# A change to a kernel

A Trainium2 kernel in raw Bass. Each change is traced through the code before it is run; then its result is given, and at the end why.

## The inputs

From the reference program:

~~~python
D_MODEL = 1024
BATCH = 1
SEQ = 512
DEPTH = 2
HEAD_DIM = 64
N_HEADS = D_MODEL // HEAD_DIM
N_MIXERS = 4
GROUP_HEADS = N_HEADS // N_MIXERS
GROUP_WIDTH = GROUP_HEADS * HEAD_DIM
D_FF = 4 * D_MODEL
NORM_EPS = 1e-6
Q_BLOCK = 128
NEG_INF = -1e30
FORCE = 1e30
TINY = 1e-30
N_BUCKETS = 32
MAX_DISTANCE = 128
N_BIAS_HEADS = 3 * GROUP_HEADS
MOBA_BLOCK = 256
MOBA_TOPK = 3
MOBA_Q_CHUNK = 64
NSA_KV_DIM = HEAD_DIM
CMP_LEN = 32
CMP_STRIDE = 16
CMP_HIDDEN = 256
SLC_LEN = 64
SLC_TOPN = 4
WINDOW = 512
DIFF_HALF = HEAD_DIM // 2
SPLIT_SIZES = ((GROUP_WIDTH,) * 3
               + (GROUP_WIDTH,) * 3
               + (GROUP_WIDTH,)
               + (NSA_KV_DIM,) * 6
               + (3 * GROUP_HEADS,)
               + (GROUP_WIDTH,) * 3)
D_IN = sum(SPLIT_SIZES)
D_FF_2 = 2816
D_POOL = 256
POOL_WINDOWS = (2, 4, 8, 16)
POOL_GROUP = D_POOL // len(POOL_WINDOWS)
D_CONV = 256
CONV_WIDTH = 3
NA_HEADS = 8
NA_HEAD_DIM = 64
D_NA = NA_HEADS * NA_HEAD_DIM
def setup_inputs(seed=0):
    out = dict(first_inputs(seed))
    for name, value in second_inputs(seed + 1).items():
        if name != "x":
            out[name + "_2"] = value
    return out
def setup_inputs(seed=0):
    import zlib
    import numpy as np
    out = dict(_drawn_inputs(seed))
    spreads = {}
    factors = {'cmp_pos_k': 23.094,
     'cmp_pos_v': 3.044,
     'diff_lambda': 15.2,
     'pool_scale_2': 3.249,
     'rpb_2': 64.0}
    for name, (base, spread) in spreads.items():
        noise = np.random.default_rng([zlib.crc32(name.encode()), seed]).standard_normal(out[name].shape)
        drawn = base * np.exp(spread * noise) if base else spread * noise
        out[name] = jnp.asarray(drawn.astype(out[name].dtype))
    for name, factor in factors.items():
        out[name] = (out[name] * factor).astype(out[name].dtype)
    return out
~~~

## The kernel

This version passes the check below. Parts that the changes do not touch are left out, as marked.

~~~python
import math
from contextlib import ExitStack
import numpy as np
import concourse.bass as bass
from concourse import mybir
ALU = mybir.AluOpType
ACT = mybir.ActivationFunctionType
AX = mybir.AxisListType
F32 = mybir.dt.float32
F32R = mybir.dt.float32r
P = 128
DEPTH = 2
SEQ = 512
D_MODEL = 1024
NT = SEQ // P
NC = D_MODEL // P
HEAD = 64
HEADS = 4
GROUP = HEADS * HEAD
PAIRS = HEADS // 2
# ... lines 21 to 25 left out
NEG = -1e30
N_BUCKETS, MAX_DISTANCE = 32, 128
CMP_LEN, CMP_STRIDE, CMP_HIDDEN = 32, 16, 256
N_CMP = (SEQ - CMP_LEN) // CMP_STRIDE + 1
CMP_PAD = 32
SLC_LEN, SLC_TOPN = 64, 4
N_SLC = SEQ // SLC_LEN
DIFF_HALF = HEAD // 2
ALPHA = (2.0 * DEPTH) ** 0.25
POOL_WINDOWS = (2, 4, 8, 16)
GRID_W = 64
GRID_H = SEQ // GRID_W
NA_HEADS, NA_PAIRS = 8, 4
NA_COLS = 16
RPB_W = 2 * NA_COLS - 1
RPB_H = 2 * GRID_H - 1
RPB_PAD = 32
RPB_SIZE = NA_HEADS * GRID_H * RPB_W + 2 * RPB_PAD
NA_TILES = ((0, 2), (0, 3), (1, 3), (2, 2))
NA_KEYS = [n * P for _, n in NA_TILES]
NA_REACH = 3 * NA_COLS
# ... lines 47 to 53 left out
SLOTS = 4
# ... lines 55 to 84 left out
(ST_NORM, ST_SB, ST_MB, ST_DF, ST_NSA, ST_NSP, ST_OUT, ST_NORM2, ST_MLP) = (0, 1, 3, 5, 7, 8, 10, 11, 12)
STAGES1 = 13
ST_FINAL = 1 + DEPTH * STAGES1
ST_B2 = ST_FINAL + 1
# ... lines 89 to 95 stand in the diff
for _p in range(1, NA_PAIRS):
    NA_ORDER += [f"v{_p}", f"q{_p}", f"k{_p}", ("s0", "s1", "s4")[_p - 1]]
# ... lines 98 to 101 left out
STATS = 8
# ... lines 103 to 109 left out
def columns(**widths):
    at, out = 0, {}
# ... lines 112 to 115 left out
CONST, CONST_W = columns(ident=P, ones=P, neg_rows=12, head_ones=P, strict=SEQ, cover=N_SLC, past=NT * N_SLC,
                         force=NT * N_SLC, earlier=N_SLC * N_SLC, inv_count=2 * SEQ, mask_inner=NA_REACH, mask_first=NA_EDGE, mask_last=NA_EDGE)
PAR1, PAR1_W = columns(norm_attn=NC, norm_mlp=NC, final_norm=NC, pos=CMP_LEN, subln=1, lam_init=2,
                       lam=4 * DIFF_HALF, w2k=2 * HEAD, w2v=2 * HEAD)
PAR2, PAR2_W = columns(ln_g=3 * NC, ln_b=3 * NC, pool_scale=2, conv=6, pool_w=2 * HEAD)
def emit(nc, x_in, weights, const_in, bucket_in, par1_in, par2_in, table_in, rpb_in, out):
    with ExitStack() as ctx:
        def sb(name, shape, dtype=F32):
            return ctx.enter_context(nc.sbuf_tensor(name, shape, dtype))
        def sem(name):
            return ctx.enter_context(nc.semaphore(name))
        bias_rows = nc.dram_tensor("bias_rows", (12, SEQ + P), F32, kind="Internal").ap()
        bias_scratch = nc.dram_tensor("bias_scratch", (12, P, SEQ + P), F32, kind="Internal").ap()
# ... lines 129 to 136 left out
        par1 = sb("par1", [P, PAR1_W])
        par2 = sb("par2", [P, PAR2_W])
# ... lines 139 to 154 left out
        ident, ones = c("ident"), c("ones")
# ... lines 156 to 175 left out
        raw_size = NA_HEADS * GRID_H * NA_REACH
        assert place[0] + raw_size <= 32 * SEQ
        rpb_raw = big[:, place[0]:place[0] + raw_size].rearrange("p (h r k) -> p h r k", h=NA_HEADS, r=GRID_H)
# ... lines 179 to 198 left out
        def sb_unit(bufs, hh, t):
            at = P * t * (t + 1) // 2
# ... lines 201 to 203 left out
        t5_nsa = side[:, 4:8, :]
        bucket = score[:, :, :].rearrange("p b s -> p (b s)")[0:N_BUCKETS + 1, 0:SEQ + P]
        vec = prob[:, :, :].rearrange("p b s -> p (b s)")[0:12, 0:SEQ + P]
        squares = space[:, 16:16 + NC, :]
# ... lines 208 to 210 left out
        stat = rows[:, 1, :]
# ... lines 212 to 232 left out
        cmp_bias = sb("cmp_bias", [P, NT, HEADS, CMP_PAD])
        cmp_mask = sb("cmp_mask", [P, NT, HEADS, CMP_PAD])
# ... lines 235 to 241 left out
        scp = [bank("score0"), bank("score1")]
        trp = [bank("trans0"), bank("trans1")]
        outp, spare = bank("outp"), bank("spare")
        w_loaded = [sem(f"w_loaded{s}") for s in range(SLOTS)]
        pieces_done = sem("pieces_done")
        evacuated = [sem("evacuated0"), sem("evacuated1")]
        const_rest = sem("const_rest")
        const_loaded, x_loaded, table_loaded = sem("const_loaded"), sem("x_loaded"), sem("table_loaded")
        par_loaded, rpb_loaded = sem("par_loaded"), sem("rpb_loaded")
# ... lines 251 to 258 stand in the diff
        squared, summed, rstd_ready = sem("squared"), sem("summed"), sem("rstd_ready")
        stat_ready, ln_stat_ready = sem("stat_ready"), sem("ln_stat_ready")
        ln_summed, centred, ln_squared, ln_var, ln_rstd, ln_scaled = (
            sem("ln_summed"), sem("centred"), sem("ln_squared"), sem("ln_var"), sem("ln_rstd"), sem("ln_scaled"))
        lam_dots, lam_exps = sem("lam_dots"), sem("lam_exps")
        v_ready = sem("v_ready")
        v_turned, v_copied = sem("v_turned"), sem("v_copied")
        pair_ready = sem("pair_ready")
        bias_ready = sem("bias_ready")
        scores_ready, biased, exped, normed = sem("scores_ready"), sem("biased"), sem("exped"), sem("normed")
        sel_ready = sem("sel_ready")
        transposed, pt_ready, pv_done = sem("transposed"), sem("pt_ready"), sem("pv_done")
        sb_scores, sb_z, sb_log, sb_arg, sb_prob = (sem("sb_scores"), sem("sb_z"), sem("sb_log"), sem("sb_arg"),
                                                    sem("sb_prob"))
        df_weight, df_sq, df_sum, df_rstd = (sem("df_weight"), sem("df_sq"),
                                                        sem("df_sum"), sem("df_rstd"))
        hid_out, hid_turned, low_cleared = sem("hid_out"), sem("hid_turned"), sem("low_cleared")
        ns_turned, blocks_ready, hid_copied, hid_sq, hid_poly, hid_exp, gelu_ready = (
            sem("ns_turned"), sem("blocks_ready"), sem("hid_copied"), sem("hid_sq"),
            sem("hid_poly"), sem("hid_exp"), sem("gelu_ready"))
        cmp_kv, cmp_copied, cmp_scores, cmp_shift, cmp_exp, pc_ready, pc_turned, pc_copied, imp_ready = (
            sem("cmp_kv"), sem("cmp_copied"), sem("cmp_scores"), sem("cmp_shift"), sem("cmp_exp"),
            sem("pc_ready"), sem("pc_turned"), sem("pc_copied"), sem("imp_ready"))
        gate_exp = sem("gate_exp")
        silu_ready = sem("silu_ready")
        pooled, pool_mm = sem("pooled"), sem("pool_mm")
        pair_read = sem("pair_read")
# ... lines 286 to 294 stand in the diff
            eng.wait_ge(const_loaded, 16)
            for s, value in waits:
                eng.wait_ge(s, value)
        def begin(eng, stage):
            settle(eng, *[(end, stage) for end in (pe_end, act_end, dve_end, pool_end)])
        def finish(eng, end):
            eng.drain().then_inc(end, 1)
        @block.sync
        def _(sp):
            first = CONST["neg_rows"][1]
            sp.dma_start(const[:, 0:first], const_in[:, 0:first]).then_inc(const_loaded, 16)
            sp.dma_start(space[:, 0:2 * NT, :].rearrange("p (t h) s -> p t (h s)", t=NT),
                         x_in.rearrange("(t p) d -> p t d", p=P)).then_inc(x_loaded, 16)
            def piece(offset, width, slot, split):
                if split is not None:
                    sp.wait_ge(split_done, split)
                sp.dma_start(wraw[:, slot, 0:width], bass.AP(weights.tensor, offset, [[width, P], [1, width]])
                             ).then_inc(w_loaded[slot], 16)
            size = P * PIECE
# ... lines 314 to 322 stand in the diff
            ffn = []
            for n, r_gu in zip(PARTS2, R_GU):
# ... lines 325 to 327 left out
            with sp.Fori(0, DEPTH) as layer:
                at, rounds = DEPTH * ROUNDS1 * SLOTS * size, ROUND_B2
                for k, w in runs:
                    with sp.Fori(0, k) as r:
# ... lines 332 to 340 left out
        def _(pe):
            def product(slot, rnd, accum, n=NC, hi=opH, lo=opL, ready=None):
                pe.wait_ge(split_done, rnd * SLOTS + slot + 1)
                for k in range(n):
# ... lines 345 to 349 left out
                    mm = pe.matmul(accum[:, :], wL[:, slot, w], hi[:, k, :], start=False, stop=k == n - 1)
                mm.then_inc(pieces_done, 1)
# ... lines 352 to 360 left out
                         (lambda k: (hid_ready, hids + k + 1)) if r == 0 else None)
# ... lines 362 to 368 stand in the diff
                settle(pe, (ln_stat_ready, n + 1))
                pe.matmul(scp[0][:, :], ones, stat, start=True, stop=True).then_inc(ln_summed, 1)
                for k in range(NC):
                    pe.wait_ge(ln_squared, n * NC + k + 1)
                    mm = pe.matmul(scp[1][:, :], ones, squares[:, k, :], start=k == 0, stop=k == NC - 1)
                mm.then_inc(ln_var, 1)
                finish(pe, pe_end)
            def projection(it, rnd, gp, ready=None):
                for j in range(SLOTS):
                    pe.wait_ge(evacuated[j % 2], gp + j // 2)
                    pe.wait_ge(split_done, rnd * SLOTS + j + 1)
                    for k in range(NC):
# ... lines 381 to 386 left out
                        mm = pe.matmul(accum, wL[:, j, w], opH[:, k, :], start=False, stop=k == NC - 1)
                        if k == NC - 1:
                            mm.then_inc(pieces_done, 1)
# ... lines 390 to 392 left out
                for t in range(NT):
                    mm = pe.transpose(spare[:, t * P:(t + 1) * P], vT[:, t * P:(t + 1) * P], ident)
                mm.then_inc(v_turned, 1)
# ... lines 396 to 399 left out
            def turn_probs(m, width, tb):
                if m >= 2:
                    pe.wait_ge(pt_ready, tb + m - 1)
                for j in range(width // P):
                    mm = pe.transpose(trp[m % 2][:, j * P:(j + 1) * P], m_prob[0][:, j * P:(j + 1) * P], ident)
                mm.then_inc(transposed, 1)
            m_prob = [None]
            def apply_values(m, tb, hh, t, width, values, first=True, last=True, extra=None):
# ... lines 408 to 412 left out
                for j in range(n):
                    mm = pe.matmul(o, values(j), probT[:, m % 2, j * P:(j + 1) * P],
                                   start=first and extra is None and j == 0, stop=last and j == n - 1)
                mm.then_inc(pv_done, 1)
            def softmax_maps(mb, nb, tb, maps, fill):
                n = len(maps)
                for i in range(n + LAG + 1):
                    if i < n:
# ... lines 421 to 423 left out
                        pe.matmul(scp[i % 2][:, 0:width], q, k, start=True, stop=True).then_inc(scores_ready, 1)
# ... lines 425 to 473 left out
            def differential(layer, turn, pair, fill):
# ... lines 475 to 479 left out
                for i in range(U + LAG + 1):
                    if i < U:
                        hh, t = units[i]
                        for half in range(2):
                            m = 2 * i + half
                            at = HEAD * hh + DIFF_HALF * half
# ... lines 486 to 502 left out
                pe.wait_ge(df_sq, layer * PAIRS + pair + 1)
                pe.matmul(spare[:, :], c("head_ones"), score[:, 0, :], start=True, stop=True).then_inc(df_sum, 1)
                finish(pe, pe_end)
            def nsa_select(layer):
# ... lines 507 to 541 left out
                for t in range(NT):
                    for pair in range(PAIRS):
                        at = (t * PAIRS + pair) * 2 * CMP_PAD
                        mm = pe.matmul(trp[0][:, at:at + 2 * CMP_PAD], side[:, 4 + pair, t * P:(t + 1) * P],
                                       kc_diag[:, :], start=True, stop=True)
                mm.then_inc(cmp_scores, 1)
                for n, src, to in ((0, pc, trp[1]), (1, pcg, trp[0])):
                    pe.wait_ge(pc_ready, layer * 2 + n + 1)
                    for t in range(NT):
                        mm = pe.transpose(to[:, t * P:(t + 1) * P], src[:, t, :, :].rearrange("p a b -> p (a b)"),
                                          ident)
                    mm.then_inc(pc_turned, 1)
                    if n == 0:
                        pe.wait_ge(pc_copied, layer * 2 + 1)
                        for t in range(NT):
                            mm = pe.matmul(scp[0][:, t * N_SLC:(t + 1) * N_SLC], pcT[:, t * P:(t + 1) * P],
                                           c("cover"), start=True, stop=True)
                        mm.then_inc(imp_ready, 1)
                finish(pe, pe_end)
            def nsa_pair(layer, pair):
                pe.wait_ge(pair_ready, layer * PAIRS + pair + 1)
# ... lines 563 to 575 left out
            def na_piece(layer, n, ready=None):
# ... lines 577 to 579 left out
                for k in range(NC):
# ... lines 581 to 585 left out
                    mm = pe.matmul(accum, wL[:, slot, w], opH[:, k, :], start=False, stop=k == NC - 1)
                    if k == NC - 1:
                        mm.then_inc(pieces_done, 1)
                    if k in (2, 5, NC - 1):
                        yield
            def na_turn_values(layer, pair):
                pe.wait_ge(v_ready, layer * NA_PAIRS + (DEPTH * 6 + pair + 1))
                for t in range(NT):
                    mm = pe.transpose(spare[:, t * P:(t + 1) * P], vT[:, t * P:(t + 1) * P], ident)
                mm.then_inc(v_turned, 1)
            def neighbourhood(layer, ready):
# ... lines 597 to 612 left out
                def turn(u):
                    n = NA_TILES[u % NT][1]
                    for hh in range(2):
# ... lines 616 to 618 left out
                        for j in range(n):
                            mm = pe.transpose(trp[hh][:, j * P:(j + 1) * P],
                                              prob[:, 2 * (u % 2) + hh, j * P:(j + 1) * P], ident)
                        mm.then_inc(transposed, 1)
                def values(u):
# ... lines 624 to 631 left out
                    for j in range(n):
                        for hh in range(2):
                            mm = pe.matmul(outp[HEAD * hh:HEAD * (hh + 1), t * P:(t + 1) * P], v_head(hh, v)(k0 + j),
                                           probT[:, hh, j * P:(j + 1) * P], start=j == 0, stop=j == n - 1)
                            if j == n - 1:
                                mm.then_inc(pv_done, 1)
# ... lines 638 to 656 left out
                for i in range(2):
                    settle(pe, (pooled, layer * 2 + i + 1))
                    for g in range(2):
                        mm = pe.matmul(half_of(scp[i], g)[:, :], half_of(p2("pool_w"), g)[:, i * HEAD:(i + 1) * HEAD],
                                       half_of(side[:, i, :], g), start=True, stop=True)
                    mm.then_inc(pool_mm, 1)
# ... lines 663 to 672 left out
            for k in range(NC):
                if k >= 2:
                    pe.wait_ge(evacuated[k % 2], k // 2)
                for t in range(NT):
                    at = t * D_MODEL + k * P
                    mm = pe.transpose(acc[k % 2][:, t * P:(t + 1) * P], big[:, at:at + P], ident)
                mm.then_inc(x_turned, 1)
            pe.wait_ge(table_loaded, 32)
            pe.matmul(scp[0][0:12, 0:SEQ], tab33[:, :], bucket[:, 0:SEQ], start=True, stop=True)
            pe.matmul(scp[1][0:12, 0:P], tab33[:, :], bucket[:, SEQ:SEQ + P], start=True, stop=True
# ... lines 683 to 691 stand in the diff
                    next(fill, None)
                    begin(pe, stage + (turn + ST_SB))
# ... lines 694 to 697 left out
                with pe.Fori(0, PAIRS) as pair:
                    begin(pe, stage + pair + ST_NSP)
                    nsa_pair(layer, pair)
                with pe.Fori(0, R_OUT) as r:
                    four(layer * ROUNDS1 + r + ROUND_OUT, layer * GPS1 + r * 2 + (GP_SETUP + GP_OUT),
                         ready=op_ready(layer * SPLITS1 + 1))
                finish(pe, pe_end)
                norm(layer * 2 + 1)
                with pe.Fori(0, PARTS1) as part:
                    rounds = layer * ROUNDS1 + part * R_PART1 + ROUND_MLP
                    gps = layer * GPS1 + part * GP_PART1 + (GP_SETUP + GP_MLP)
                    with pe.Fori(0, R_UP) as r:
# ... lines 710 to 716 stand in the diff
                hids = layer * (2 * sum(PARTS2)) + DEPTH * PARTS1 * PART
                ffn(layer * SPLITS2 + (SPLIT_B2 - 1), rounds, gps, hids)
                layer_norm(layer * 3)
                neighbourhood(layer, op_ready(layer * SPLITS2 + SPLIT_B2))
                with pe.Fori(0, R_OUT) as r:
                    four(rounds + r + ROUND_OUT2, gps + r * 2 + GP_OUT2,
                         ready=op_ready(layer * SPLITS2 + (SPLIT_B2 + 1)))
                finish(pe, pe_end)
# ... lines 725 to 728 left out
            for n in range(2 * NT):
# ... lines 730 to 732 left out
                for k in range(NC // 2):
                    mm = pe.transpose(acc[n % 2][:, k * P:(k + 1) * P],
                                      xT[:, half * NC // 2 + k, t * P:(t + 1) * P], ident)
                mm.then_inc(out_turned, 1)
        @block.scalar
        def _(act):
# ... lines 739 to 748 left out
            def norm(n):
                act.wait_ge(summed, n + 1)
                power(rows[:, 0, :], scp[0][:, :], 1.0 / D_MODEL, eps_norm, rstd_ready)
# ... lines 752 to 754 left out
            def layer_norm(n):
                for k in range(NC):
                    act.wait_ge(centred, n * NC + k + 1)
                    act.activation(squares[:, k, :], xT[:, k, :], ACT.Square).then_inc(ln_squared, 1)
# ... lines 759 to 767 left out
            def project1(layer, turn):
# ... lines 769 to 772 left out
                done = layer * (ROUNDS1 * SLOTS) + turn * SLOTS
# ... lines 774 to 865 left out
            def nsa_select(layer):
# ... lines 867 to 876 left out
                copy(rows[0:HEAD, 1, 0:CMP_HIDDEN], scp[0][0:HEAD, 0:CMP_HIDDEN]).then_inc(hid_out, 1)
# ... lines 878 to 890 left out
                for h in range(HEADS):
                    at = slice(h * CMP_PAD, (h + 1) * CMP_PAD)
# ... lines 893 to 908 left out
            def neighbourhood(layer):
                mb = layer * (2 * NA_UNITS) + DEPTH * MAPS1
                tb = layer * (2 * NA_UNITS) + DEPTH * TRS1
                def out_of(n):
# ... lines 913 to 915 left out
                    src, done = acc[n % 2][:, :], evacuated[n % 2]
                    by_row = src.rearrange("p (r c) -> p r c", r=GRID_H)
                    if name[0] == "q":
                        copy(q.rearrange("p (t r c) -> p r t c", r=GRID_H, t=NT),
                             src.rearrange("p (r t c) -> p r t c", r=GRID_H, t=NT), HEAD ** -0.5).then_inc(done, 1)
                    elif name[0] == "k":
                        copy(kk.rearrange("p (c r) -> p r c", r=GRID_H), by_row).then_inc(done, 1)
                    elif name[0] == "v":
                        copy(vT.rearrange("p (c r) -> p r c", r=GRID_H), by_row).then_inc(done, 1)
                        act.drain().then_inc(v_ready, 1)
                    else:
                        copy(side[:, int(name[1]), :], src).then_inc(done, 1)
# ... lines 928 to 964 left out
            def ffn(stage, rounds, count):
                begin(act, stage)
                act.preload_act_table(ACT.Silu)
                for r_gu, n in zip(R_GU, PARTS2):
                    with act.Fori(0, r_gu) as r:
                        for j in range(2):
                            settle(act, (pieces_done, r * SLOTS + rounds * SLOTS + 2 * j + 1),
                                   *[(evacuated[1], r * 2 + count)][j:])
                            act.activation(evac[:, j, :], acc[0][:, :], ACT.Silu).then_inc(evacuated[0], 1)
                            act.drain().then_inc(silu_ready, 1)
# ... lines 975 to 983 stand in the diff
            for k in range(0, NC, 2):
# ... lines 985 to 987 left out
            copy(vec[:, 0:SEQ], scp[0][0:12, 0:SEQ])
            copy(vec[:, SEQ:SEQ + P], scp[1][0:12, 0:P])
            act.drain().then_inc(vec_copied, 1)
            act.wait_ge(vec_copied, 1)
            def load_t5(to, head, heads):
                act.dma_start(to, bass.AP(bias_scratch.tensor, head * (P * (SEQ + P)) + (P - 1),
                                          [[SEQ + P - 1, P], [P * (SEQ + P), heads], [1, SEQ]])
                              ).then_inc(t5_loaded, 16)
            act.dma_start(bias_rows[:, :], vec).then_inc(rows_stored, 16)
            for k in range(NC):
# ... lines 998 to 1013 stand in the diff
                act.activation(lam2, lam_tmp, ACT.Exp).then_inc(lam_exps, 1)
                for out_of in project1(layer, 0):
                    out_of()
# ... lines 1017 to 1032 stand in the diff
                for k in range(NC):
                    op_high(mixT, k)
                finish(act, act_end)
                begin(act, stage + ST_NORM2)
                norm(layer * 2 + 1)
# ... lines 1038 to 1043 stand in the diff
                    for j in range(PART):
                        waits = [(pieces_done, done + j + 1)]
                        if j >= 2:
                            waits.append((hid_ready, tiles + j - 1))
                        settle(act, *waits)
# ... lines 1049 to 1053 left out
            norm(2 * DEPTH)
            norm_high(2 * DEPTH, xT)
            finish(act, act_end)
# ... lines 1057 to 1076 stand in the diff
                    op_high(mixT, k)
                finish(act, act_end)
# ... lines 1079 to 1086 left out
            for n in range(2 * NT):
                act.wait_ge(out_turned, n + 1)
                copy(big[:, n * SEQ:(n + 1) * SEQ], acc[n % 2][:, :]).then_inc(out_copied, 1)
                if n % 2:
                    t = n // 2
                    act.wait_ge(out_copied, n + 1)
                    act.dma_start(out[t * P:(t + 1) * P, :], big[:, t * D_MODEL:(t + 1) * D_MODEL]
                                  ).then_inc(stored, 16)
            act.wait_ge(stored, 16 * NT)
        @block.vector
        def _(dve):
# ... lines 1098 to 1116 left out
            def norm(n, gain, to, at):
                dve.wait_ge(rstd_ready, n + 1)
                for k in range(NC):
                    dve.scalar_tensor_tensor(to[:, k, :], xT[:, k, :], gain[:, k:k + 1], rows[:, 0, :],
                                             ALU.mult, ALU.mult).then_inc(op_raw, 1)
                    if k % 2 == 0 and k > 0:
                        chunk_low(to, at, k - 2)
                chunk_low(to, at, NC - 2)
            def layer_norm(n, which, at):
                dve.wait_ge(ln_summed, n + 1)
                for k in range(NC):
                    dve.scalar_tensor_tensor(xT[:, k, :], scp[0][:, :], -1.0 / D_MODEL, xT[:, k, :],
                                             ALU.mult, ALU.add).then_inc(centred, 1)
# ... lines 1130 to 1141 left out
            def bias_map(m, width, mb, bias, selected=None):
# ... lines 1143 to 1147 left out
                settle(dve, *waits)
                to, src = score[:, m % 2, 0:width], scp[m % 2][:, 0:width]
                dve.tensor_tensor_reduce(to, src, bias, -1.0, 3e38,
                                         ALU.add, ALU.min, negmax[:, m % STATS:m % STATS + 1]).then_inc(biased, 1)
            def reciprocal_of(m, mb, gate=None):
                col = slice(m % STATS, m % STATS + 1)
# ... lines 1154 to 1184 left out
            def t5_cols(a, hh, t):
                return a[:, hh, SEQ - (t + 1) * P:SEQ]
# ... lines 1187 to 1192 stand in the diff
                one_row = blocks[:, 0:SEQ // CMP_PAD, :].rearrange("p a b -> p (a b)")
                for i, (hh, t) in enumerate(units):
                    w = (t + 1) * P
                    dve.wait_ge(sb_scores, ub + i + 1)
                    dve.tensor_tensor(sb_unit(sb_z_buf, hh, t), scp[i % 2][:, 0:w], c("strict")[:, SEQ - w:SEQ], ALU.add
# ... lines 1198 to 1200 left out
                for hh in range(2):
# ... lines 1202 to 1209 left out
                    dve.tensor_tensor(sb_t[hh], sb_t[hh], sb_z_buf[hh], ALU.add).then_inc(sb_arg, 1)
# ... lines 1211 to 1217 left out
            def differential(layer, turn, pair, after):
                mb = layer * MAPS1 + pair * (2 * U) + MAPS_DF
                ub = layer * (2 * U) + pair * U
                t5_wait(dve, layer, pair + PAIRS)
                for i in range(U + 1):
# ... lines 1223 to 1226 left out
                    if i >= 1:
# ... lines 1228 to 1230 left out
                        col = slice(m % STATS, m % STATS + 2)
# ... lines 1232 to 1238 left out
                        first, second = df_probs[u % 4]
# ... lines 1240 to 1246 left out
                dve.wait_ge(df_rstd, layer * PAIRS + pair + 1)
# ... lines 1248 to 1361 left out
            def neighbourhood(layer):
# ... lines 1363 to 1370 left out
                def add_bias(u):
# ... lines 1372 to 1375 left out
                    for hh in range(2):
# ... lines 1377 to 1382 left out
                        settle(dve, *waits)
# ... lines 1384 to 1388 left out
                def normalise(u):
                    m = 2 * u
                    col = slice(m % STATS, m % STATS + 2)
# ... lines 1392 to 1482 left out
            dve.memset(cmp_bias[:, :, :, :], NEG)
# ... lines 1484 to 1486 left out
                dve.tensor_copy(xT[:, k, :], acc[1][:, :]).then_inc(evacuated[1], 1)
# ... lines 1488 to 1502 stand in the diff
                begin(dve, stage + ST_NORM)
                dve.wait_ge(par_loaded, layer * 16 + 16)
                norm(layer * 2, p1("norm_attn"), mixT, layer * SPLITS1)
# ... lines 1506 to 1508 left out
                dve.tensor_reduce(lam_tmp, lam_prod.rearrange("p (a d) -> p a d", a=2), AX.X, ALU.add
# ... lines 1510 to 1524 left out
                    split(layer * ROUNDS1 + ROUND_SB, s)
# ... lines 1526 to 1531 stand in the diff
                nsa_select(layer)
                with dve.Fori(0, PAIRS) as pair:
                    begin(dve, stage + pair + ST_NSP)
# ... lines 1535 to 1543 left out
                with dve.Fori(0, PARTS1) as part:
# ... lines 1545 to 1550 left out
                        dve.drain()
                        hidden_low(j, raw[:, j % 2, :])
                    add_out(rounds + R_UP)
                finish(dve, dve_end)
            begin(dve, ST_FINAL)
            norm(2 * DEPTH, p1("final_norm"), xT, DEPTH * SPLITS1)
            finish(dve, dve_end)
            with dve.Fori(0, DEPTH) as layer:
# ... lines 1559 to 1565 stand in the diff
                begin(dve, stage + ST_OUT2)
                op_low(mixT, layer * SPLITS2 + (SPLIT_B2 + 1))
# ... lines 1568 to 1576 left out
        def _(pool):
# ... lines 1578 to 1611 left out
            def window_means(i):
# ... lines 1613 to 1621 left out
                at, done = 0, 0
                for w in POOL_WINDOWS[0:2 * i + 2]:
# ... lines 1624 to 1626 left out
                    pool.tensor_tensor(pads[to][:, span], pads[at][:, span.start - lo:span.stop - lo],
                                       pads[at][:, span.start + hi:span.stop + hi], ALU.add)
                    pool.drain()
                    at = to
                    if w in POOL_WINDOWS[2 * i:2 * i + 2]:
                        g = slice(HEAD * done, HEAD * (done + 1))
                        pool.tensor_tensor(pcT[g], pads[at][g, border:border + SEQ],
                                           c("inv_count")[g, i * SEQ:(i + 1) * SEQ], ALU.mult)
                        pool.drain()
# ... lines 1636 to 1646 stand in the diff
                low_stage(stage + ST_NORM, mixT, layer * SPLITS1)
                for turn in range(len(CORES1)):
# ... lines 1649 to 1652 left out
                with pool.Fori(0, PAIRS) as pair:
                    begin(pool, stage + pair + ST_NSP)
                    settle(pool, (t5_loaded, layer * (T5_LOADS * 16) + pair * 16 + (2 * PAIRS * 16 + 32)))
                    mb = layer * MAPS1 + pair * (2 * U) + MAPS_NS
                    def select(n):
# ... lines 1658 to 1661 left out
                        pool.tensor_tensor(
# ... lines 1663 to 1665 left out
                            ALU.add).then_inc(sel_ready, 1)
# ... lines 1667 to 1670 left out
                out_stage(stage + ST_OUT, layer * SPLITS1 + 1, gps + GP_OUT, stat_ready, True)
                low_stage(stage + ST_NORM2, mixT, layer * SPLITS1 + 2)
                stat_stage(stage + ST_MLP, gps + (GPS1 - NC // 2), stat_ready, True)
            low_stage(ST_FINAL, xT, DEPTH * SPLITS1)
            with pool.Fori(0, DEPTH) as layer:
                stage = layer * STAGES2 + ST_B2
                gps = layer * GPS2 + GP_B2
# ... lines 1678 to 1684 stand in the diff
                    for to, cols, mask, last in ((first_bias, slice(NA_COLS, NA_REACH), "mask_first", 0),
                                                 (inner_bias, slice(0, NA_REACH), "mask_inner", 2),
# ... lines 1687 to 1689 left out
                        for hh in range(2):
                            rel = rpb_raw[:, pair * 2 + hh]
# ... lines 1692 to 1709 left out
def _constants():
# ... lines 1711 to 1734 left out
    for name, tile in (("first", 0), ("inner", 1), ("last", NT - 1)):
        left = np.clip(tile * NA_COLS + qc - NA_COLS // 2, 0, GRID_W - NA_COLS)
        first, n = NA_TILES[tile]
# ... lines 1738 to 1744 left out
def _pieces(inputs):
# ... lines 1746 to 1751 left out
    at = np.concatenate([[0], np.cumsum(sizes)]).tolist()
# ... lines 1753 to 1759 left out
        for first, fourth in zip((0, 3, 14), sides):
# ... lines 1761 to 1776 left out
    for l in range(DEPTH):
# ... lines 1778 to 1789 left out
        for name in NA_ORDER:
            n = int(name[1])
            lo = n * P if name[0] == "s" else heads + "qkv".index(name[0]) * NA_HEADS * HEAD + n * P
            put(w[:, lo:lo + P])
        for d in range(NC):
            put(g["w_out_2"][l][:, d * P:(d + 1) * P])
        ffn("ffn2")
# ... lines 1797 to 1804 stand in the diff
    def chunks(v):
        return v.reshape(-1, P).T
    for l in range(DEPTH):
# ... lines 1808 to 1813 left out
        put(a, PAR1, l, "lam_init", np.tile(np.array([init, 1.0 - init], np.float32), (P, 1)))
        put(a, PAR1, l, "lam", np.tile(g["diff_lambda"][l].reshape(1, -1), (P, 1)))
        for n in "kv":
            put(a, PAR1, l, f"w2{n}", g[f"cmp_{n}_w2"][l].reshape(2, P, HEAD).transpose(1, 0, 2))
        put(b, PAR2, l, "ln_g", chunks(g["ln_g_2"][l]))
# ... lines 1819 to 1825 stand in the diff
    from concourse.bass_utils import run_bass_kernel_spmd
    g = {k: np.asarray(v) for k, v in inputs.items()}
    par1, par2 = _parameters(g)
    const, bucket = _constants()
    rpb = np.stack([g["rpb_2"][:, :, GRID_H - 1 - r:RPB_H - r] for r in range(GRID_H)], 1)
    rpb = np.pad(rpb.reshape(DEPTH, GRID_H, 1, -1), ((0, 0), (0, 0), (0, 0), (RPB_PAD, RPB_PAD)))
    rpb = np.ascontiguousarray(np.broadcast_to(rpb, (DEPTH, GRID_H, NA_COLS, RPB_SIZE)))
# ... lines 1833 to 1848 left out
~~~

## The check

Each version is built for the chip and then run in the instruction-level simulator with its race detector on. The run must end, and the outputs must be finite and agree with the reference within bounds. A version can fail by a data race, a semaphore race, a deadlock, NaN or inf, wrong values, a read of memory that it has not written, or a refusal by the build. The simulator fills memory that was never written with NaN and refuses most reads of bytes that still belong to an earlier tile.

## Change 1, to the kernel above

~~~diff
--- before.py
+++ after.py
@@ -89,7 +89,7 @@
 ST_FFN1, ST_LN0, ST_NA, ST_OUT2, ST_LN1, ST_FFN2, ST_LN2 = range(7)
 STAGES2 = 7
 ST_END = ST_B2 + DEPTH * STAGES2
-T5_LOADS = 3 * PAIRS
+T5_LOADS = 3 * PAIRS + 1
 NA_UNITS = NA_PAIRS * NT
 NA_STEPS = NA_UNITS + 2
 NA_ORDER = ["v0", "q0", "k0"]
@@ -251,8 +251,8 @@
         split_done = sem("split_done")
         op_raw, op_hi, op_lo, op_lo_pool = sem("op_raw"), sem("op_hi"), sem("op_lo"), sem("op_lo_pool")
         hid_ready, relu_ready = sem("hid_ready"), sem("relu_ready")
-        nsa_bias_stored, rows_stored = sem("nsa_bias_stored"), sem("rows_stored")
-        bias_stored, t5_loaded, stored = sem("bias_stored"), sem("t5_loaded"), sem("stored")
+        bias_stored = sem("bias_stored")
+        rows_stored, t5_loaded, stored = sem("rows_stored"), sem("t5_loaded"), sem("stored")
         pe_end, act_end, dve_end, pool_end = sem("pe_end"), sem("act_end"), sem("dve_end"), sem("pool_end")
         x_turned, vec_ready, vec_copied, tab_set, zeroed = (sem("x_turned"), sem("vec_ready"), sem("vec_copied"),
                                                             sem("tab_set"), sem("zeroed"))
@@ -286,9 +286,6 @@
         out_turned, out_copied = sem("out_turned"), sem("out_copied")
         def big_pad(n, wide):
             return big[:, n * wide:(n + 1) * wide]
-        def spread_bias(eng, head, done):
-            eng.dma_start(bias_scratch[head:head + HEADS],
-                          bias_rows[head:head + HEADS].unsqueeze(1).to_broadcast([HEADS, P, SEQ + P])).then_inc(done, 16)
         block = ctx.enter_context(nc.Block())
         def settle(eng, *waits):
             waits = [(s, eng.compute_val(value)) for s, value in waits]
@@ -314,9 +311,6 @@
             for s in range(SLOTS):
                 piece(s * size, PIECE, s, None)
             sp.dma_start(const[:, first:], const_in[:, first:]).then_inc(const_rest, 16)
-            sp.wait_ge(rows_stored, 16)
-            spread_bias(sp, 0, bias_stored)
-            spread_bias(sp, 2 * HEADS, bias_stored)
             with sp.Fori(1, DEPTH * ROUNDS1) as r:
                 for s in range(SLOTS):
                     piece(r * (SLOTS * size) + s * size, PIECE, s, r * SLOTS + s - SLOTS + 1)
@@ -362,7 +356,7 @@
             def op_ready(n):
                 return lambda k: ((op_lo, op_lo_pool)[k % 2], n * (NC // 2) + (k // 2 + 1))
             def norm(n):
-                settle(pe, (stat_ready, n + 1))
+                settle(pe, (stat_ready, n))
                 pe.matmul(scp[0][:, :], ones, stat, start=True, stop=True).then_inc(summed, 1)
                 finish(pe, pe_end)
             def layer_norm(n):
@@ -683,9 +677,13 @@
                       ).then_inc(vec_ready, 1)
             pe.wait_ge(vec_copied, 1)
             finish(pe, pe_end)
+            for k in range(NC):
+                pe.wait_ge(squared, k + 1)
+                mm = pe.matmul(scp[0][:, :], ones, squares[:, k, :], start=k == 0, stop=k == NC - 1)
+            mm.then_inc(summed, 1)
+            finish(pe, pe_end)
             with pe.Fori(0, DEPTH) as layer:
                 stage = layer * STAGES1 + 1
-                norm(layer * 2)
                 rest_of(projection1(layer, 0, op_ready(layer * SPLITS1)))
                 for turn, kind in enumerate(CORES1):
                     fill = projection1(layer, turn + 1)
@@ -710,7 +708,7 @@
                         four(r + rounds, r * 2 + gps, ready=op_ready(layer * SPLITS1 + 2))
                     down(rounds + R_UP, gps + PART // 2, layer * (PARTS1 * PART) + part * PART, PART)
                 finish(pe, pe_end)
-            norm(2 * DEPTH)
+                norm(layer * 2 + 2)
             with pe.Fori(0, DEPTH) as layer:
                 stage = layer * STAGES2 + ST_B2
                 rounds, gps = layer * ROUNDS2 + ROUND_B2, layer * GPS2 + GP_B2
@@ -975,9 +973,13 @@
                     rounds, count = rounds + r_gu + R_DOWN, count + n + NC // 2
                 act.preload_act_table_set("natural_log_exp_and_others")
                 finish(act, act_end)
+            def load_par1(layer):
+                act.dma_start(par1[:, :], par1_in[bass.ds(layer, 1)].rearrange("o p n -> p (o n)")
+                              ).then_inc(par_loaded, 16)
             act.preload_act_table_set("natural_log_exp_and_others")
             act.dma_start(bucket, bucket_in).then_inc(table_loaded, 16)
             act.dma_start(tab33[0:N_BUCKETS, :], table_in).then_inc(table_loaded, 16)
+            load_par1(0)
             act.wait_ge(const_loaded, 16)
             act.wait_ge(zeroed, 1)
             copy(tab33[N_BUCKETS:N_BUCKETS + 1, :], c("neg_rows")[N_BUCKETS:N_BUCKETS + 1, :]).then_inc(tab_set, 1)
@@ -998,16 +1000,15 @@
                 act.wait_ge(evacuated[k % 2], k // 2 + 1)
                 act.activation(squares[:, k, :], xT[:, k, :], ACT.Square).then_inc(squared, 1)
             act.wait_ge(rows_stored, 16)
-            spread_bias(act, HEADS, nsa_bias_stored)
-            act.wait_ge(nsa_bias_stored, 16)
-            load_t5(t5_nsa, HEADS, HEADS)
+            for head in (HEADS, 0, 2 * HEADS):
+                act.dma_start(bias_scratch[head:head + HEADS],
+                              bias_rows[head:head + HEADS].unsqueeze(1).to_broadcast([HEADS, P, SEQ + P])
+                              ).then_inc(bias_stored, 16)
             act.wait_ge(const_rest, 16)
             finish(act, act_end)
             with act.Fori(0, DEPTH) as layer:
                 stage = layer * STAGES1 + 1
                 begin(act, stage + ST_NORM)
-                act.dma_start(par1[:, :], par1_in[bass.ds(layer, 1)].rearrange("o p n -> p (o n)")
-                              ).then_inc(par_loaded, 16)
                 norm(layer * 2)
                 norm_high(layer * 2, mixT)
                 act.wait_ge(lam_dots, layer + 1)
@@ -1017,16 +1018,17 @@
                 finish(act, act_end)
                 for turn, kind in enumerate(CORES1):
                     begin(act, stage + (turn + ST_SB))
+                    if turn == 0:
+                        act.wait_ge(bias_stored, 48)
+                        load_t5(t5_nsa, HEADS, HEADS)
                     if kind != "stick":
-                        act.wait_ge(bias_stored, 32)
                         load_t5(pair_bias[:, :, 0:SEQ], turn % 2 * 2 + (0 if kind == "moba" else 2 * HEADS), 2)
                     core = dict(stick=stick_breaking, moba=moba, diff=differential)[kind]
                     core(layer, turn, turn % 2, project1(layer, turn + 1))
                 begin(act, stage + ST_NSA)
                 nsa_select(layer)
-                with act.Fori(0, PAIRS) as pair:
-                    begin(act, stage + pair + ST_NSP)
-                    act.wait_ge(bias_stored, 32)
+                for pair in range(PAIRS):
+                    begin(act, stage + (pair + ST_NSP))
                     load_t5(pair_bias[:, :, 0:SEQ], pair * 2 + HEADS, 2)
                     nsa_pair(layer, pair)
                 begin(act, stage + ST_OUT)
@@ -1038,6 +1040,7 @@
                 norm_high(layer * 2 + 1, mixT)
                 finish(act, act_end)
                 begin(act, stage + ST_MLP)
+                load_par1(layer + 1)
                 with act.Fori(0, PARTS1) as part:
                     done = layer * (ROUNDS1 * SLOTS) + part * (R_PART1 * SLOTS) + ROUND_MLP * SLOTS
                     tiles = layer * (PARTS1 * PART) + part * PART
@@ -1057,20 +1060,16 @@
             with act.Fori(0, DEPTH) as layer:
                 stage = layer * STAGES2 + ST_B2
                 begin(act, stage + ST_FFN1)
-                act.dma_start(par2[:, :], par2_in[bass.ds(layer, 1)].rearrange("o p n -> p (o n)")
+                act.dma_start(par2[:, :], par2_in[bass.ds(layer, 1), :, 0:PAR2_W].rearrange("o p n -> p (o n)")
                               ).then_inc(par_loaded, 16)
                 ffn(stage + ST_FFN1, layer * ROUNDS2 + ROUND_B2, layer * GPS2 + GP_B2)
                 begin(act, stage + ST_LN0)
                 layer_norm(layer * 3)
                 shift(layer * 3, 0)
                 begin(act, stage + ST_NA)
-                for row in range(GRID_H):
-                    act.dma_start(
-                        rpb_raw[row * NA_COLS:(row + 1) * NA_COLS].rearrange("p h r k -> p (h r) k"),
-                        bass.AP(rpb_in.tensor,
-                                layer * (GRID_H * NA_COLS * RPB_SIZE) + (row * NA_COLS * RPB_SIZE + RPB_PAD - 1),
-                                [[RPB_SIZE - 1, NA_COLS], [RPB_W, NA_HEADS * GRID_H], [1, NA_REACH]])
-                    ).then_inc(rpb_loaded, 16)
+                act.dma_start(rpb_raw.rearrange("p h r k -> p (h r k)"),
+                              par2_in[bass.ds(layer, 1), :, PAR2_W:PAR2_W + raw_size].rearrange("o p n -> p (o n)")
+                              ).then_inc(rpb_loaded, 16)
                 neighbourhood(layer)
                 begin(act, stage + ST_OUT2)
                 for k in range(NC):
@@ -1187,6 +1186,16 @@
             units = [(hh, t) for hh in range(2) for t in range(NT)]
             def t5_wait(eng, layer, n):
                 settle(eng, (t5_loaded, layer * (T5_LOADS * 16) + n * 16 + 32))
+            def compressed_bias(layer):
+                dve.wait_ge(t5_loaded, layer * (T5_LOADS * 16) + 16)
+                for t in range(NT):
+                    n = (t + 1) * P // CMP_STRIDE - 1
+                    first = (NT - 1 - t) * P + CMP_LEN - 1
+                    dve.tensor_copy(cmp_bias[:, t, :, 0:n],
+                                    t5_nsa[:, :, first:first + (n - 1) * CMP_STRIDE + 1:CMP_STRIDE])
+                dve.drain()
+                dve.tensor_scalar(cmp_mask[:, :, :, :].rearrange("p t h n -> p (t h n)"),
+                                  cmp_bias[:, :, :, :].rearrange("p t h n -> p (t h n)"), NEG / 10, None, ALU.is_gt)
             def stick_breaking(layer, turn, pair, after):
                 ub, tb = layer * (2 * U) + pair * U, layer * TRS1 + pair * U + TR_SB
                 dve.memset(blocks[:, 0:SEQ // CMP_PAD, :], 1.0)
@@ -1488,15 +1497,6 @@
             for s in range(SLOTS):
                 dve.wait_ge(w_loaded[s], 16)
                 split_piece(s)
-            dve.wait_ge(t5_loaded, 16)
-            for t in range(NT):
-                n = (t + 1) * P // CMP_STRIDE - 1
-                first = (NT - 1 - t) * P + CMP_LEN - 1
-                dve.tensor_copy(cmp_bias[:, t, :, 0:n],
-                                t5_nsa[:, :, first:first + (n - 1) * CMP_STRIDE + 1:CMP_STRIDE])
-            dve.drain()
-            dve.tensor_scalar(cmp_mask[:, :, :, :].rearrange("p t h n -> p (t h n)"),
-                              cmp_bias[:, :, :, :].rearrange("p t h n -> p (t h n)"), NEG / 10, None, ALU.is_gt)
             finish(dve, dve_end)
             with dve.Fori(0, DEPTH) as layer:
                 stage = layer * STAGES1 + 1
@@ -1526,6 +1526,8 @@
                 finish(dve, dve_end)
                 for turn, kind in enumerate(CORES1):
                     begin(dve, stage + (turn + ST_SB))
+                    if turn == 1:
+                        compressed_bias(layer)
                     core = dict(stick=stick_breaking, moba=moba, diff=differential)[kind]
                     core(layer, turn, turn % 2, splits(layer * ROUNDS1 + (turn + 1), turn + 1 < len(CORES1)))
                 begin(dve, stage + ST_NSA)
@@ -1559,7 +1561,7 @@
                 stage = layer * STAGES2 + ST_B2
                 ffn(stage + ST_FFN1, layer * ROUNDS2 + ROUND_B2, layer * (2 * sum(PARTS2)))
                 begin(dve, stage + ST_LN0)
-                dve.wait_ge(par_loaded, layer * 16 + 16 * (DEPTH + 1))
+                dve.wait_ge(par_loaded, layer * 16 + 16 * (DEPTH + 2))
                 layer_norm(layer * 3, 0, layer * SPLITS2 + SPLIT_B2)
                 begin(dve, stage + ST_NA)
                 neighbourhood(layer)
@@ -1636,11 +1638,6 @@
                         pool.tensor_tensor(side[g, i, :], pcT[g], side[g, i, :], ALU.subtract)
                         done += 1
                 pool.drain().then_inc(pooled, 1)
-            for k in range(1, NC):
-                pool.wait_ge(squared, k + 1)
-                pool.tensor_tensor(stat, squares[:, 0, :] if k == 1 else stat, squares[:, k, :], ALU.add)
-                pool.drain()
-            pool.drain().then_inc(stat_ready, 1)
             finish(pool, pool_end)
             with pool.Fori(0, DEPTH) as layer:
                 stage = layer * STAGES1 + 1
@@ -1678,7 +1675,7 @@
                 stat_stage(stage + ST_FFN1, gps + (GP_FFN - NC // 2), ln_stat_ready, False)
                 low_stage(stage + ST_LN0, xT, layer * SPLITS2 + SPLIT_B2)
                 begin(pool, stage + ST_NA)
-                settle(pool, (rpb_loaded, layer * (GRID_H * 16) + GRID_H * 16))
+                settle(pool, (rpb_loaded, layer * 16 + 16))
                 mb = layer * (2 * NA_UNITS) + DEPTH * MAPS1
                 gp = layer * GPS2 + (GP_B2 + GP_NA)
                 for pair in range(NA_PAIRS):
@@ -1797,8 +1794,8 @@
     out.append(np.zeros(SLOTS * P * PIECE, np.float32))
     return np.concatenate(out)
 def _parameters(g):
-    a = np.zeros((DEPTH, P, PAR1_W), np.float32)
-    b = np.zeros((DEPTH, P, PAR2_W), np.float32)
+    a = np.zeros((DEPTH + 1, P, PAR1_W), np.float32)
+    b = np.zeros((DEPTH, P, PAR2_W + NA_HEADS * GRID_H * NA_REACH), np.float32)
     def put(to, cols, l, name, v):
         lo, hi = cols[name]
         to[l, :, lo:hi] = v.reshape(P, -1)
@@ -1819,7 +1816,14 @@
         put(b, PAR2, l, "ln_b", chunks(g["ln_b_2"][l]))
         put(b, PAR2, l, "pool_scale", chunks(g["pool_scale_2"][l]))
         put(b, PAR2, l, "conv", g["conv_w_2"][l].reshape(3, 2, P).transpose(2, 1, 0))
+        table = np.pad(g["rpb_2"][l].reshape(-1), (RPB_PAD, RPB_PAD))
+        row, col = np.arange(P) // NA_COLS, np.arange(P) % NA_COLS
+        at = (RPB_PAD - 1 + (np.arange(NA_HEADS) * RPB_H * RPB_W)[None, :, None, None]
+              + ((GRID_H - 1 - row)[:, None, None, None] + np.arange(GRID_H)[None, None, :, None]) * RPB_W
+              - col[:, None, None, None] + np.arange(NA_REACH)[None, None, None, :])
+        b[l, :, PAR2_W:] = table[at].reshape(P, -1)
         put(b, PAR2, l, "pool_w", g["pool_w_2"][l].reshape(2, P, HEAD).transpose(1, 0, 2))
+    a[DEPTH] = a[DEPTH - 1]
     return a, b
 def kernel(**inputs):
     import concourse.bacc as bacc
~~~

### Trace

1. The hunks in order:
- `T5_LOADS` goes from 6 to 7.
- `nsa_bias_stored` is gone, and so is `spread_bias`.
- SP no longer waits on `rows_stored` or issues spreads.
- PE `norm` waits for `stat_ready` at n instead of n + 1.
- PE setup sums `squares` into `scp[0]`, increments `summed` and finishes. The loop's `norm(layer * 2)` moves to the layer end as `norm(layer * 2 + 2)`.
- ACT gains `load_par1`, called with 0 at the start and with `layer + 1` in ST_MLP.
- ACT issues all three bias spreads on `bias_stored`.
- `t5_nsa` is loaded in every layer at turn 0 after `bias_stored` 48, and the NSA pair loop becomes static.
- `rpb_raw` comes by one DMA from a widened `par2_in`.
- DVE `compressed_bias` moves to turn 1, and the `par_loaded` base becomes `DEPTH + 2`.
- Pool drops its sum of squares, and its `rpb_loaded` target becomes 16 per layer.
- The host arrays grow: `a` to three layers, `b` by 3072 columns.

2. Bias rows. `rows_stored` gets 16 from one DMA, and ACT waits for it before the spreads. Heads 4, 0 and 8 cover disjoint rows 4-7, 0-3 and 8-11 of `bias_scratch`. The three DMAs together give 48. ACT waits for 48 at turn 0, before any `load_t5`, so no partial count can satisfy it. The later loads sit behind that wait on the same issuing engine. Closed.

3. Do the `t5_loaded` targets match? In layer 0 the NSA load gives 16. The two moba and two diff loads reach 32, 48, 64 and 80, and the two NSA pair loads reach 96 and 112. `t5_wait` with n = 0 asks 32 and with n = 3 asks 80. Pool asks `2 * PAIRS * 16 + 32` = 96 for pair 0 and 112 for pair 1. In layer 1 the base is 112: `compressed_bias` asks 128 and n = 0 asks 144. The next load after the NSA one is at a later turn, whose `begin` needs DVE's finish of turn 1, so 16 cannot be filled by a second DMA. The counts agree.

4. `t5_nsa` is `side[:, 4:8, :]`, and PE reads `side[:, 4 + pair]` as a query in `nsa_select`. Could a projection write there between turn 0 and turn 1? The destination lines of `project1` and the stick-breaking aliases are left out, so no fault is shown. In the printed part, the copies in `compressed_bias` are drained before `tensor_scalar` reads `cmp_bias`. The earlier memset leaves the cells past n at NEG, and rewriting them in layer 1 falls behind the stage boundary after the previous `nsa_select`.

5. Setup norm. PE waits for `vec_copied` before writing `scp[0]`, and ACT has drained its copies by then. Each matmul k waits for `squared` k + 1, with start at k = 0 and stop at k = 7. `squares` is `space[:, 16:24]`, while the x input occupies `space[:, 0:8]`. ACT needs `evacuated` from transposes that PE has already issued, so no cycle forms. `summed` becomes 1, which is what ACT's `norm(0)` awaits.

6. Stage counts for PE: setup gives 1 and the square sum gives 2, as the old `norm(0)` did. The MLP of layer 0 gives 14 and `norm(2)` gives 15; layer 1 begins its turns with stage 14 + 1 = 15. The last trip runs `norm(4)`, as before. With the Pool setup increment gone, `stat_ready` reaches 1 for n = 1, 2 for n = 2 and 4 for n = 4. `settle(pe, (stat_ready, n))` fits.

7. The rpb path. `raw_size` = 8 * 8 * 48 = 3072, which equals the new columns. Indices run from 31 - 15 = 16 to 31 + 3255 + 434 + 47 = 3767, inside 3720 + 64 = 3784. For row r, head h and relative row j, the table row is 7 - r + j, as in the old slices. Entries that cross a row edge may differ; the mask construction is partly left out, but the values stay finite. `rpb_loaded` at 16 and 32 matches one DMA per layer.

8. The `par_loaded` sequence: `load_par1(0)` gives 16, `load_par1(1)` in layer 0's MLP 32, `load_par1(2)` in layer 1's MLP 48, and par2 gives 64 and 80. DVE asks 16 and 32 in the two layers, then 64 and 80. The numbers agree, and `a[DEPTH] = a[DEPTH - 1]` supplies finite data for the third load.

9. Who reads `par1` after the third load, and behind which wait? In ST_MLP of layer 1, ACT issues the DMA that writes all of `par1[:, :]`. DVE then runs `begin(dve, ST_FINAL)` and `norm(2 * DEPTH, p1("final_norm"), xT, ...)`, which reads `gain[:, k:k + 1]` from `par1`. The printed `norm` waits only for `rstd_ready`. `begin` waits for the four end semaphores.

10. Does ACT's end cover the DMA? `finish` is `eng.drain().then_inc(end, 1)`. The Trainium skill's DMA page says the ordering an author has is the DMA's completion semaphore, at its full increment; ACT going idle says nothing of it. DVE's latest printed `par_loaded` wait before ST_FINAL is 32, the layer 1 load. The first wait that covers 48 is the 64 in ST_LN0, after the read. Before the change the last `par1` DMA was the one waited for at 32, so the read was covered.

11. Could an unseen wait cover it? `rstd_ready` comes from ACT's power after `summed`, and none of those printed lines touches `par_loaded`. Some MLP body lines are left out, but no printed line shows a wait there. Equal bytes in layers 1 and 2 keep the values right, yet the write and the read remain unordered.

12. Does `load_par1(1)` have the same gap? DVE in layer 1 waits for 32 before `norm(layer * 2, ...)`, and `begin` of ST_MLP puts the DMA after the ST_NORM2 reads. That one closes.

13. Forecast: the counts of the moved work hold. The one open access is the third `par1` DMA against DVE's read of `final_norm`, ordered by nothing printed, on every schedule. The race detector is expected to report a data race on `par1`.

Verdict before the run: it fails with a data race (chance of passing: 12 in 100).

### Result

The version failed with a data race.

~~~text
RaceCondition: Single-core race (core 0)
READ(par1) without proper synchronization with prior op WRITE(par1) that updates par_loaded to 48, but this READ only waited on par_loaded >= 32. The prior op is SDMA packets on HWDGE queue of Activation (qActDynamicHW) engines 0,1,2,3,4,5,6,7,8,9,10,11,12,13,14,15 (#22 on engine 0).
Prior Instruction I-8240 : ACT DMACopy out=[dt.float32@par1_set:[[443, 128], [1, 443]], R64[Activation_bcreg0_lo:Activation_bcreg0_hi]] in=[dt.float32@in_par1_set:R[Activation_tmp_8238][[443, 128], [1, 443]], R64[Activation_bcreg0_lo:Activation_bcreg0_hi]] queue=qActDynamicHW mode=Copy oob_is_err=True cce_op=AluOpType.bypass single_packet=False ant_dge_precooked=True  update:S[par_loaded]+=16
Current Instruction I-11297 : DVE TensorScalarPtr wait:S[rstd_ready]>=5 out=[dt.float32@xT_set:[[4096, 128], [1, 512]]] in=[dt.float32@xT_set:[[4096, 128], [1, 512]], dt.float32@par1_set+16:[[443, 128], [1, 1]], dt.float32@rows_set:[[1024, 128], [1, 512]]] op0=AluOpType.mult reverse0=False op1=AluOpType.mult reverse1=False apply_transpose=False is_tensor_scalar_addr=False is_scalar_tensor_tensor=True is_tensor_tensor_scan=False negate_second_output=False  update:S[op_raw]++1
~~~

## Trying a fix

Steps 9 to 11 of the trace found this. The WRITE that takes `par_loaded` to 48 is ACT's `load_par1(2)`; the READ of `par1_set+16` behind `rstd_ready>=5` is DVE's `norm(2 * DEPTH, ...)`, whose last counted wait was 32. DVE must wait for 48 before that norm.

~~~diff
--- before.py
+++ after.py
@@ -1556,4 +1556,5 @@
                 finish(dve, dve_end)
             begin(dve, ST_FINAL)
+            dve.wait_ge(par_loaded, 16 * (DEPTH + 1))
             norm(2 * DEPTH, p1("final_norm"), xT, DEPTH * SPLITS1)
             finish(dve, dve_end)
~~~

Three `par1` loads give exactly 48, so the new wait covers the last one in full and cannot hang. The next increment, to 64, is issued after ACT's `begin` for `ST_FFN1`, which needs DVE's end of `ST_FINAL`, so it is ordered after the wait. The waits for 64 and 80 stay as they are. The remaining risk is a fault in the second half, such as the moved `rpb_raw` load, that the first stop hid; its counts and indices agree. Chance of passing: 88 in 100.

The patched version passed the check.

The run confirms the cause and the count of 48, and no second fault showed; the patched version was not run on a chip. The patch cures the fault with one wait and keeps every part of the change. DVE now cannot start the final norm before the load lands. A wait for 48 on ACT ahead of its `norm(2 * DEPTH)` would be another place, since `rstd_ready` follows it; that was not tried.

## Why change 1 failed

The deciding rule is the one of the Trainium skill's DMA page: only the full completion increment tells that a DMA's data has landed, so the drain in ACT's `finish` orders nothing for the load. Before the change two loads were made, and the wait for 32 in the layer loop covered the second.

On a chip the order is equally missing, but `a[DEPTH] = a[DEPTH - 1]` makes the third load rewrite the bytes already there. Wrong values are therefore unlikely; this is not run.

The trace in hindsight. The forecast was right, and for the real cause: steps 9 and 10 decided it. Step 11 rested partly on left-out MLP lines, and the message settles that doubt by stating that only 32 was waited for. Step 4 left the `side` aliases open because their lines are left out; the patched version keeps them and passes in the simulator, as it does the counts of steps 3, 6 and 8.

To carry over. When a parameter load is moved ahead by one loop trip, count the DMAs against the waits up to the first read after the loop: a wait that counts the extra last load, ordered before that read on the reading engine or on one that the read follows, covers it; that the load brings the same bytes does not.
